# A change to a kernel

A Trainium2 kernel in Tile. Each change is traced through the code before it is run; then its result is given, and at the end why.

## The inputs

From the reference program:

~~~python
D_MODEL = 1024
BATCH = 1
SEQ = 2048
DEPTH = 1
CHUNK = 64
N_META = 16
D_MIX = D_MODEL
HEAD_DIM = 64
LRU_WIDTH = D_MIX // 4
LRU_HEADS = LRU_WIDTH // HEAD_DIM
CONV_A = 4
LRU_C = 8.0
FOX_WIDTH = D_MIX // 2
FOX_HEADS = FOX_WIDTH // HEAD_DIM
Q_BLOCK = 128
RWKV_WIDTH = D_MIX - LRU_WIDTH - FOX_WIDTH
RWKV_HEADS = RWKV_WIDTH // HEAD_DIM
W_RANK = 64
A_RANK = 64
G_RANK = 128
V_RANK = 32
GN_EPS = 64e-5
A_COLS = 2 * LRU_WIDTH
B_COLS = 3 * FOX_WIDTH + FOX_HEADS
C_COLS = 3 * RWKV_WIDTH + W_RANK + A_RANK + G_RANK
D_IN = A_COLS + B_COLS + C_COLS
C_SPLITS = (RWKV_WIDTH, 2 * RWKV_WIDTH, 3 * RWKV_WIDTH, 3 * RWKV_WIDTH + W_RANK, 3 * RWKV_WIDTH + W_RANK + A_RANK)
D_FF = 2816
CONV_F = 3
EPS = 1e-6
kernel_name = "hybrid_lru_fox_rwkv7_stream_block"
~~~

The reference program's inputs, by name, type and shape:

~~~text
x: float32 [1, 2048, 1024]
meta_tokens: float32 [16, 1024]
norm_mix_pre: float32 [1, 1024]
norm_mix_post: float32 [1, 1024]
norm_ffn_pre: float32 [1, 1024]
norm_ffn_post: float32 [1, 1024]
w_in: float32 [1, 1024, 3080]
w_out: float32 [1, 1024, 1024]
lru_conv_w: float32 [1, 4, 256]
lru_conv_b: float32 [1, 256]
lru_gate_a_w: float32 [1, 4, 64, 64]
lru_gate_a_b: float32 [1, 256]
lru_gate_x_w: float32 [1, 4, 64, 64]
lru_gate_x_b: float32 [1, 256]
lru_lambda: float32 [1, 256]
fox_f_bias: float32 [1, 8]
rwkv_mu: float32 [1, 1024]
rwkv_w0: float32 [1, 256]
rwkv_w_up: float32 [1, 64, 256]
rwkv_a0: float32 [1, 256]
rwkv_a_up: float32 [1, 64, 256]
rwkv_g_up: float32 [1, 128, 256]
rwkv_v0: float32 [0, 256]
rwkv_v_down: float32 [0, 256, 32]
rwkv_v_up: float32 [0, 32, 256]
rwkv_k_k: float32 [1, 256]
rwkv_k_a: float32 [1, 256]
rwkv_r_k: float32 [1, 4, 64]
rwkv_ln_w: float32 [1, 256]
rwkv_ln_b: float32 [1, 256]
ffn_up: float32 [1, 1024, 5632]
ffn_conv: float32 [1, 3, 5632]
ffn_down: float32 [1, 2816, 1024]
~~~

## The kernel

This version passes the check below. Parts that the changes do not touch are left out, as marked.

~~~python
from contextlib import ExitStack, nullcontext
import concourse.bass as bass
import concourse.tile as tile
from concourse import mybir
from concourse.masks import make_identity
from concourse._compat import with_exitstack
F32 = mybir.dt.float32
F32R = mybir.dt.float32r
BF16 = mybir.dt.bfloat16
I32 = mybir.dt.int32
AF = mybir.ActivationFunctionType
ALU = mybir.AluOpType
# ... lines 13 to 15 left out
P = 128
D = 1024
KD = D // P
META = 16
SEQ = 2048
T = SEQ + META
# ... lines 22 to 39 left out
    def n(self, s):
        self.uid += 1
        return f"{s}_{self.uid}"
# ... lines 43 to 82 left out
def rstd_of(core, v, src, width, junk):
    ss = v[:, 4:5]
    if core.root:
        half = width // 2
        sums = ss, v[:, 5:6]
        for i, acc in enumerate(sums):
# ... lines 89 to 91 left out
    core.nc.scalar.activation(junk, src, AF.Square, accum_out=ss)
    return rstd_from(core.nc, v, ss, width, core.apart)
def norm_transpose(core, pools, psum, src, rows, gain, pieces):
# ... lines 95 to 101 left out
    transpose_split(core, psum, xt, rows, pieces)
def transpose_split(core, psum, xt, rows, pieces):
    nc = core.nc
    for k0 in range(0, KD, 4):
        ps = psum.tile([P, 4, P], F32, tag="mm", name=core.n("pst"))
# ... lines 107 to 111 left out
        for hi, lo, c, r0, n in pieces:
# ... lines 113 to 121 left out
    pool, tag, bufs = raws
    raw = pool.tile(list(hi.shape), F32, tag=tag, name=core.n("raw"), bufs=bufs)
    core.loaded = core.nc.sync.dma_start(raw[:], src)
# ... lines 125 to 131 left out
    tiles = [(0, META)] + [(META + P * i, P) for i in range(SEQ // P)]
    cuts = ((0, 4, 7), (7, 10, 13), (13, 15, 17))[part]
    return [tiles[a:e] for a, e in zip(cuts, cuts[1:])]
def w_in_norm(core, pools, psum, x, meta, gain, part):
    blocks = []
    for b, tl in enumerate(w_in_tokens(part)):
# ... lines 138 to 142 left out
    for t0, n, tl, hi, lo in blocks:
        for s, rows in tl:
            src = meta if s < META else x[s - META : s - META + rows, :]
            norm_transpose(core, pools, psum, src, rows, gain, [(hi, lo, s - t0, 0, rows)])
# ... lines 147 to 149 left out
def w_in_weights(core, pools, w_in, c0, scr, part):
    if part == 0:
        src = w_in[:, c0 : c0 + P].rearrange("(k p) c -> p k c", p=P)
        pair = split_load(core, pools["w"], (pools["nt"], "nt_x", None), src, [P, KD, P], "w")
    else:
        pair = [pools["w"].tile([P, KD, P], F32R, tag=s, name=core.n(s)) for s in ("wh", "wl")]
    for t, kept in zip(pair, w_in_kept(scr, c0)):
        t = t[:].rearrange("p k c -> p (k c)").bitcast(F32)
        core.loaded = core.nc.sync.dma_start(*((kept, t) if part == 0 else (t, kept)))
    return pair
def w_in_step(core, pools, psum, weights, block, kind, c0, scr):
# ... lines 161 to 164 left out
    ps = psum.tile([P, 512], F32, tag="mm", name=core.n("psp"))
# ... lines 166 to 168 left out
        sc = 0.125 if kind == "q" else 1.0
        r0 = c0 - (512 if kind == "q" else 1024)
        oh = st.tile([P, 400], F32R, tag="sth", name=core.n("sth"))
# ... lines 172 to 183 left out
    def turn():
        r0 = c0 - 1536
        pt = psum.tile([P, 4, P], F32, tag="mm", name=core.n("psv"))
        for i, (s, rows) in enumerate(tl):
# ... lines 188 to 202 left out
def w_in_gate(core, pools, psum, w_in, blocks, scr, part):
# ... lines 204 to 216 left out
    for t0, n, tl, hi, lo in blocks:
        ps = psum.tile([P, 512], F32, tag="mm", name=core.n("psf"))
# ... lines 219 to 227 left out
def w_in_part(core, pools, psum, w_in, blocks, scr, part):
    yield from w_in_gate(core, pools, psum, w_in, blocks, scr, part)
    units = [("c", 2056 + P * i) for i in range(8)] + [("a", P * i) for i in range(4)]
    units += [(s, c + P * i) for s, c in (("k", 1024), ("v", 1536), ("q", 512)) for i in range(4)]
    waiting = [None]
    def step(*args):
        after = w_in_step(core, pools, psum, *args, scr)
        if waiting[0]:
            waiting[0]()
        waiting[0] = after
# ... lines 238 to 247 left out
def scratch(tc, ctx, core):
    dr = ctx.enter_context(tc.tile_pool(name="scr", bufs=1, space=DRAM))
    scr = {
# ... lines 251 to 256 left out
        "den": dr.tile([8, T], F32, name="scr_den"),
# ... lines 258 to 270 left out
NH = 8
NKT = 17
NEG = -1e30
KHALF = META + 8 * P
MAX_CUTS = [0, 400, 912, 1424, 1936, 2064]
def attn_consts(core):
    nc = core.nc
    c = core.const
    core.future = c.tile([META, META], F32, name="future")
    core.futureb, core.identb = (c.tile([P, P], BF16, name=s) for s in ("futureb", "identb"))
    for t, n in ((core.future, META), (core.futureb, P)):
        nc.gpsimd.memset(t[:], 0.0)
        nc.gpsimd.affine_select(
            out=t[:], in_=t[:], compare_op=ALU.is_ge, fill=NEG, base=0, pattern=[[-1, n]], channel_multiplier=1
        )
    nc.vector.tensor_copy(core.identb[:], core.ident[:])
    core.ones_row = c.tile([1, P], F32, name="ones_row")
    nc.vector.memset(core.ones_row[:], 1.0)
    core.ccol = c.tile([P, NKT, NH], F32, name="ccol")
    nc.vector.memset(core.ccol[:], 0.0)
    core.cref = c.tile([P, NKT, NH], F32, name="cref")
    core.ncref = c.tile([1, NKT, NH], F32, name="ncref")
    core.ctail = c.tile([NH, META], F32, name="ctail")
    nc.vector.memset(core.ctail[:], 0.0)
    core.ones_col = c.tile([P, 1], F32R, name="ones_col")
    nc.vector.memset(core.ones_col[:].bitcast(F32), 1.0)
    core.ones_64 = c.tile([META, 64], F32, name="ones_64")
    nc.vector.memset(core.ones_64[:], 1.0)
    core.ones_8 = c.tile([NH, 1], F32, name="ones_8")
    nc.vector.memset(core.ones_8[:], 1.0)
def gate_block(core, R, f_bias, scr, tl):
    nc = core.nc
    t0, n = tl[0][0], sum(r for _, r in tl)
    if t0 == 0:
        core.fb = core.const.tile([NH, 1], F32, name="fb")
        nc.sync.dma_start(core.fb[:], f_bias.rearrange("(h o) -> h o", o=1))
    def new(s, dt=F32):
        return R.t([NH, 400], s, dt)[:, :n]
    x = new("k")
    nc.sync.dma_start(x, scr["f"][:, t0 : t0 + n])
    a = new("r")
    nc.scalar.activation(a, x, AF.Abs, bias=core.fb[:])
    nc.scalar.activation(a, a, AF.Exp, scale=-1.0)
    nc.scalar.activation(a, a, AF.Ln, bias=1.0)
    nc.vector.tensor_scalar(x, x, core.fb[:], 0.0, op0=ALU.add, op1=ALU.min)
    nc.vector.tensor_tensor(x, x, a, op=ALU.subtract)
    o = META if t0 else 0
    call = R.t([NH, 512], "sq")[:, : o + n]
    c = call[:, o:]
    if o:
        nc.vector.tensor_copy(call[:, :o], core.ctail[:])
    nc.vector.tensor_tensor_scan(
        c, core.ones_8[:].to_broadcast([NH, n]), x, core.ctail[:, META - 1 :], op0=ALU.mult, op1=ALU.add
    )
    nc.vector.tensor_copy(core.ctail[:], c[:, n - META :])
    nc.sync.dma_start(scr["c"][:, t0 : t0 + n], c)
    ch, cl = new("k", F32R), new("r", F32R)
    nc.scalar.activation(ch, c, AF.Copy, scale=-1.0)
    nc.vector.scalar_tensor_tensor(cl, c, -1.0, ch, op0=ALU.mult, op1=ALU.subtract)
    if t0 == 0:
        nc.sync.dma_start(scr["ch"][:], ch[:, :META].bitcast(F32))
        nc.sync.dma_start(scr["cl"][:], cl[:, :META].bitcast(F32))
    j0, full = (t0 - o) // P, (o + n) // P
    ps = R.pe()
    for i in range(full):
        nc.tensor.transpose(ps[:, NH * i : NH * i + NH], call[:, P * i : P * i + P], core.ident[:NH, :NH])
    js = slice(j0, j0 + full)
    nc.vector.tensor_copy(core.ccol[:, js].rearrange("p j h -> p (j h)"), ps[:, : NH * full])
    if t0 + n == T:
        ps = R.pe()
        nc.tensor.transpose(ps[:META, :NH], call[:, P * full :], core.ident[:NH, :NH])
        nc.vector.tensor_copy(core.ccol[:META, NKT - 1], ps[:META, :NH])
        js = slice(j0, j0 + full + 1)
    ps = R.pe()
    w = (js.stop - js.start) * NH
    nc.tensor.matmul(
        ps[:, :w], core.ones_row[:], core.ccol[0:1, js].rearrange("p j h -> p (j h)"), start=True, stop=True
    )
    nc.vector.tensor_copy(core.cref[:, js].rearrange("p j h -> p (j h)"), ps[:, :w])
    nc.scalar.activation(core.ncref[:, js].rearrange("p j h -> p (j h)"), ps[0:1, :w], AF.Copy, scale=-1.0)
class Attn:
    def __init__(self, core, pool, psum, more, scr):
        self.core, self.pool, self.psum, self.more, self.scr = core, pool, psum, more, scr
        self.wide, self.bank, self.place = False, 0, 0
        nc = self.nc = core.nc
        self.clock, self.later, self.serial, self.added = 0, [], 0, 0
        self.pending, self.loads, self.steps, self.beside = None, [], [], iter(())
        self.turn = {"k": 1, "q2": 0}
        self.ring = {s: [] for s in self.turn}
        self.rest, self.parity, self.decay = [], 0, [None, None]
        for i in range(self.AHEAD + 1):
            q2 = pool.tile([P, 512], F32R, tag=f"q2_{i}", name=core.n("q2"), bufs=1)
            nc.vector.memset(q2[0:64].bitcast(F32), 0.0)
            self.ring["q2"].append(q2)
            if i > 1:
                continue
            k1 = pool.tile([P, 2, KHALF], F32R, tag=f"k1_{i}", name=core.n("k1"), bufs=1)
            k2 = pool.tile([P, 2, KHALF], F32R, tag=f"k2_{i}", name=core.n("k2"), bufs=1)
            v1 = pool.tile([P, 2, NKT // 2 + 1, 64], F32, tag=f"v1_{i}", name=core.n("v1"), bufs=1)
            nc.gpsimd.memset(k2[0:64].bitcast(F32), 0.0)
            nc.gpsimd.memset(k2[0:1].bitcast(F32), 1.0)
            self.ring["k"].append((k1, k2, v1))
    def fixed(self, q, k, ones):
        if q is not None:
            self.nc.vector.memset(q[64:128].bitcast(F32), 0.0)
            self.nc.vector.memset(q[64 : 64 + ones + 2].bitcast(F32), 1.0)
            self.nc.vector.memset(q[64 : 64 + ones].bitcast(F32), 0.0)
        if k is not None:
            self.nc.gpsimd.memset(k[64:128].bitcast(F32), 0.0)
            self.nc.gpsimd.memset(k[64 : 64 + ones].bitcast(F32), 1.0)
    def next(self, s):
        self.turn[s] = (self.turn[s] + 1) % len(self.ring[s])
        return self.ring[s][self.turn[s]]
    def t(self, shape, tag, dt=F32, bufs=2):
        return self.pool.tile(shape, dt, tag=tag, name=self.core.n(tag), bufs=bufs)
# ... lines 386 to 395 stand in the diff
        r = slice(64 * h, 64 * h + 64)
        if n <= KHALF:
            i, half = divmod(self.place, 2)
            self.place = (self.place + 1) % 4
            k1, k2, v1 = (t[:, half] for t in self.ring["k"][i])
        else:
            k1, k2, v1 = self.next("k")
            k1, k2 = (t[:].rearrange("p h t -> p (h t)") for t in (k1, k2))
            v1 = v1[:].rearrange("p h j d -> p (h j) d")
        k1f, k2f = k1.bitcast(F32), k2.bitcast(F32)
        spans = self.spans(n)
        def span(i):
            t, a, e = spans[i]
            nc.sync.dma_start(t, scr["c"][h : h + 1, a:e].broadcast_to([P, e - a]))
        span(0)
        self.rest.extend(lambda i=i: span(i) for i in range(1, len(spans)))
        nc.sync.dma_start(k1f[0:64, :n], scr["kh"][r, :n])
        nc.sync.dma_start(k2f[64:128, :n], scr["kh"][r, :n])
        nc.sync.dma_start(k1f[64:128, :n], scr["kl"][r, :n])
        def values():
            nc.sync.dma_start(v1[:, : nt - 1], scr["v"][: n - META, r].rearrange("(j p) d -> p j d", p=P))
            nc.sync.dma_start(v1[:META, nt - 1], scr["v"][n - META : n, r])
        self.loads.append(values)
        return k1, k2, v1, spans
    def spans(self, n):
        self.parity ^= 1
        if n <= KHALF:
            if not self.decay[0]:
                self.decay[0] = self.pool.tile([P, 1440], F32, tag="decay0", name=self.core.n("decay"), bufs=1)
            homes = (0, 400 * self.parity, 0, 400), (0, 800, 400, n)
        else:
            if not self.decay[1]:
                self.decay[1] = self.pool.tile([P, 1552], F32, tag="decay1", name=self.core.n("decay"), bufs=1)
            homes = (self.parity, 0, 0, 912), (0, 912, 912, 1424), (1, 912, 1424, n)
        return [(self.decay[i][:, o : o + e - a], a, e) for i, o, a, e in homes]
    def maxima(self, h, b, keys):
        nc, core, scr = self.nc, self.core, self.scr
        k1, k2, v1, spans = keys
        r = slice(64 * h, 64 * h + 64)
        t0, n, ref = META + 512 * b, 512, 4 * b
        qt = [(P * i, P, META + P * (4 * b + i)) for i in range(4)]
        ts = slice(t0, t0 + n)
        q1 = self.t([P, 512], "q1", F32R, self.AHEAD + 1)
        q2 = self.next("q2")
        nc.sync.dma_start(q1[0:64, :n].bitcast(F32), scr["qh"][r, ts])
        nc.sync.dma_start(q1[64:128, :n].bitcast(F32), scr["qh"][r, ts])
        nc.sync.dma_start(q2[64:128, :n].bitcast(F32), scr["ql"][r, ts])
        while self.rest:
            self.rest.pop(0)()
        nq = len(qt)
        mc = self.t([P, 4, 5], "mc")
        nc.vector.memset(mc[:], NEG)
        pieces = [
            (i, ci, x, min(y, prior + rows), qo, rows, prior)
            for i, (qo, rows, prior) in enumerate(qt)
# ... lines 451 to 457 stand in the diff
                    start=True, stop=e < prior + rows, tile_position=(lo, 0),
                )
            for ps, i, ci, a, e, qo, rows, prior in pair:
                if e == prior + rows:
                    nc.tensor.matmul(
                        ps[:rows, prior - a : e - a], core.identb[:], core.futureb[:], start=False, stop=True
                    )
            for ps, i, ci, a, e, qo, rows, prior in pair:
                c = next(t[:rows, a - x : e - x] for t, x, y in spans if x <= a < y)
                self.reduced = nc.vector.tensor_tensor_reduce(
                    ps[:rows, : e - a], ps[:rows, : e - a], c, 1.0, NEG, ALU.subtract, ALU.max,
                    mc[:rows, i, ci : ci + 1],
                )
            for _ in pair:
                yield None
        sh = self.t([P, 4], "sh")
        nc.vector.tensor_reduce(sh[:], mc[:], axis=AX.X, op=ALU.max)
        ps = self.mx()
        for i in range(nq):
            nc.tensor.transpose(ps[0:1, P * i : P * i + P], sh[:, i : i + 1], core.ident[:])
        nc.scalar.activation(q2[0:1], ps[0:1], AF.Identity, scale=-1.0, bias=core.ncref[:, ref, h : h + 1])
        bias = self.t([P, NKT], "bias", bufs=self.AHEAD + 1)
        nc.scalar.activation(
            bias[:], core.ccol[:, :, h], AF.Identity, scale=-1.0, bias=core.cref[:, ref, h : h + 1]
        )
        yield q1, q2, bias
    def shift(self, q2, rows):
        n, w = rows.shape
        self.nc.vector.tensor_tensor(
            q2[64 : 64 + n], rows.rearrange("i (o q) -> i o q", o=1).to_broadcast([n, n, w]),
            self.core.ident[:n, :n].rearrange("i (j o) -> i j o", o=1).to_broadcast([n, n, w]), op=ALU.mult,
        )
    def meta(self, pool):
        nc, core, scr = self.nc, self.core, self.scr
        tt = nc.vector.tensor_tensor
        new = lambda shape, dt: pool.tile(shape, dt, name=core.n("mt"), tag=core.n("mt"))
        q, k = new([P, 3, NH, META], F32R), new([P, 2, NH, META], F32R)
        (q1, q2, q3), (k1, k2) = (q[:, i] for i in range(3)), (k[:, i] for i in range(2))
        v = new([META, NH, 64], F32)
        nc.vector.memset(q2[64:128].bitcast(F32), 0.0)
        self.fixed(q3, k2, NH)
        heads = lambda s: scr[s][:, :META].rearrange("(h d) t -> d h t", d=64)
        for t, r0, src in ((k2, 0, "kh"), (q3, 0, "qh"), (k1, 0, "kh"), (k1, 64, "kl"), (q1, 0, "qh"), (q1, 64, "qh"), (q2, 0, "ql")):
            nc.sync.dma_start(t[r0 : r0 + 64].bitcast(F32), heads(src))
        for i, s in enumerate(("ch", "cl")):
            r = 64 + NH + i
            nc.sync.dma_start(k2[r : r + 1].bitcast(F32), scr[s][:, :META].rearrange("(o h) t -> o h t", o=1))
        nc.sync.dma_start(v[:], scr["v"][:META, :].rearrange("t (h d) -> t h d", d=64))
        yield
        eight = lambda ps, rows: ps[:rows, : NH * META].rearrange("p (h t) -> p h t", t=META)
        ps = eight(self.mx(), META)
        for h in range(NH):
            nc.tensor.matmul(ps[:, h], q3[:, h], k2[:, h], start=True, stop=True)
        p = new([META, NH, META], F32)
        sh = self.t([META, 2, NH], "ms", bufs=1)
        tt(
            p[:], ps, core.future[:META, :META].rearrange("p (o t) -> p o t", o=1).to_broadcast([META, NH, META]),
            op=ALU.add,
        )
        nc.vector.tensor_reduce(sh[:, 0].rearrange("p (h o) -> p h o", o=1), p[:], axis=AX.X, op=ALU.max)
        ref, col = core.cref[:META, 0], core.ccol[:META, 0]
        nc.vector.scalar_tensor_tensor(sh[:, 0], sh[:, 0], -1.0, ref, op0=ALU.mult, op1=ALU.subtract)
        tt(sh[:, 1], ref, col, op=ALU.subtract)
        yield
        ps = self.mx()
        nc.tensor.transpose(ps[:NH, :META], sh[:, 0], core.ident[:META, :META])
        self.shift(q2, ps[:NH, :META])
        yield
        ps = eight(self.mx(), META)
        for h in range(NH):
            nc.tensor.matmul(ps[:, h], k1[:, h], q1[:, h], start=True, stop=False)
            nc.tensor.matmul(ps[:, h], k2[:, h], q2[:, h], start=False, stop=True)
        tt(p[:], ps, sh[:, 1].rearrange("p (h o) -> p h o", o=1).to_broadcast([META, NH, META]), op=ALU.add)
        nc.scalar.activation(p[:], p[:], AF.Exp)
        nc.gpsimd.affine_select(
            out=p[:], in_=p[:], compare_op=ALU.is_ge, fill=0.0, base=0, pattern=[[0, NH], [1, META]], channel_multiplier=-1
        )
        yield
        po, den = eight(self.mx(), 64), eight(self.mx(), 64)
        for h in range(NH):
            nc.tensor.matmul(po[:, h], v[:, h], p[:, h], start=True, stop=True)
        nc.tensor.matmul(
            den.rearrange("p h t -> p (h t)"), core.ones_64[:META], p[:].rearrange("p h t -> p (h t)"),
            start=True, stop=True,
        )
        o = self.t([64, 512], "o", bufs=4)[:, : NH * META].rearrange("p (h t) -> p h t", t=META)
        nc.vector.reciprocal(o, den)
        tt(o, o, po, op=ALU.mult)
        nc.sync.dma_start(scr["mix"][256:768, :META].rearrange("(h d) t -> d h t", d=64), o)
        yield
    @staticmethod
    def pieces(b):
        ends = [META + P * (4 * b + i + 1) for i in range(4)]
        return sum(sum(a < e for a in MAX_CUTS[:-1]) for e in ends)
    def weights(self, h, b, keys, queries, fill):
        nc, core, scr = self.nc, self.core, self.scr
        k1, k2, v1, _ = keys
        q1, q2, bias = queries
        t0, n = META + 512 * b, 512
        kt = [(j, P, 0, 0, 0) for j in range(4 * b)] + [(4 * b, P, 0, P - META, META)]
        kt += [(4 * b + i, P, P * i - META, P, 0) for i in range(1, 4)]
        kt += [(4 * b + 4, META, 512 - META, META, 0)]
        ts = slice(t0, t0 + n)
        groups = [kt[g : g + self.GROUP] for g in range(0, len(kt) - 1, self.GROUP)]
        groups[-1].append(kt[-1])
        sums, done = {}, 0
        def group_scores(group):
            nonlocal done
            out = []
            for jj in range(0, len(group), 2):
                if done:
                    fill(min(1.0, (done + 2) / len(kt)))
                done += 2
                self.tick()
                for j, rows, c0, mw, mo in group[jj : jj + 2]:
                    w, ks = n - c0, P * j
                    ps = self.ps("sc", 2)
                    nc.tensor.matmul(ps[:rows, :w], k1[:, ks : ks + rows], q1[:, c0:n], start=True, stop=False)
                    self.scored = nc.tensor.matmul(
                        ps[:rows, :w], k2[:, ks : ks + rows], q2[:, c0:n], start=False, stop=True
                    )
                    p = self.pool.tile([P, 512], F32, tag="p", name=core.n("p"), bufs=self.NP)
                    last = nc.scalar.activation(p[:rows, :w], ps[:rows, :w], AF.Exp, bias=bias[:rows, j : j + 1])
                    if mw:
                        last = nc.gpsimd.affine_select(
                            out=p[:rows, :mw], in_=p[:rows, :mw], compare_op=ALU.is_ge, fill=0.0, base=mo,
                            pattern=[[1, mw]], channel_multiplier=-1,
                        )
                    out.append((p, last))
            return out
        def group_values(group, ps_, start, end):
            if start:
                sums["po"] = self.psum.tile([P, 512], F32, tag="pv", name=core.n("po"), bufs=1)
                sums["acc"] = self.t([P, 512], "acc")
            po, acc = sums["po"], sums["acc"]
            for i, ((p, _), (j, rows, c0, mw, mo)) in enumerate(zip(ps_, group)):
                at = 64 * (i % 2)
                with core.tc.issue_after(self.scored.ins):
                    mm = nc.tensor.matmul(
                        po[at : at + 64, c0:n], v1[:rows, j], p[:rows, : n - c0], start=start and i < 2,
                        stop=end and i + 2 >= len(group), tile_position=(0, at),
                    )
                self.last = mm
                if i % 2 == 0 and i + 1 < len(group):
                    core.tc.add_manual_dep(
                        mm.ins, ps_[i + 1][1].ins.name,
                        mybir.DependencyInfo(mybir.DependencyClass.Sync, mybir.DependencyReason.DATA),
                        reason="both of a pair at the same time",
                    )
            for i, ((p, _), (j, rows, c0, mw, mo)) in enumerate(zip(ps_, group)):
                if start and i == 0:
                    c1 = group[1][2]
                    if c1:
                        nc.gpsimd.tensor_copy(acc[:rows, :c1], p[:rows, :c1])
                    continue
                self.added += 1
                eng = nc.vector if self.added % self.SHARE == 0 else nc.gpsimd
                a = acc[:rows, c0:n]
                eng.tensor_tensor(a, ps_[0][0][:rows, c0:n] if start and i == 1 else a, p[:rows, : n - c0], op=ALU.add)
            if end:
                self.steps.append(self.last)
                ending(po, acc)
        def ending(po, acc):
# ... lines 621 to 624 left out
            nc.scalar.activation(oh[:, c1:n], po[64:128, c1:n], AF.Copy)
            if c1:
                nc.scalar.activation(o[:, :c1], po[0:64, :c1], AF.Copy)
            nc.vector.tensor_tensor(o[:, c1:n], po[0:64, c1:n], oh[:, c1:n], op=ALU.add)
# ... lines 629 to 631 left out
            def total():
# ... lines 633 to 635 left out
                ps = self.mx()
# ... lines 637 to 639 left out
                queue.dma_start(scr["den"][h : h + 1, ts], acc[0:1, :n])
                queue.dma_start(dcol[:, :g], scr["den"][h, ts].rearrange("(p c) -> p c", c=g))
# ... lines 642 to 653 left out
        for i, group in enumerate(groups):
# ... lines 655 to 676 left out
    def run(self, pool):
        self.queue = self.nc.sync
        ready = []
        for half, bs in enumerate(((0, 1), (2, 3))):
            if half:
                self.beside = self.meta(pool)
            for h in range(NH):
                self.wide = (half, h) >= WIDE
                keys = self.keys(h, 4 * bs[-1] + 5)
                for b in bs:
                    gen, total, out = self.maxima(h, b, keys), self.pieces(b), []
# ... lines 688 to 694 left out
        for i, step in enumerate(ready):
# ... lines 696 to 703 left out
def columns(core, pool, psum, vecs, name, out=None):
# ... lines 705 to 708 left out
    at = 0
# ... lines 710 to 712 left out
    while todo:
# ... lines 714 to 719 left out
        if at == P or not todo:
            ps = psum.tile([P, 512], F32, tag="ae", bufs=1, name=core.n("pscol"))
# ... lines 722 to 734 left out
def rwkv_consts(core, pool, psum, w):
    nc = core.nc
    c = core.const
    col = columns(
        core, pool, psum,
# ... lines 740 to 742 left out
    for i, s in enumerate(("w0", "a0", "k_k", "k_a", "r_k", "ln_w", "ln_b")):
# ... lines 744 to 748 left out
    for i, s in enumerate(("k_a", "w0", "a0")):
# ... lines 750 to 766 left out
    ps = psum.tile([P, 512], F32, tag="ae", bufs=1, name=core.n("psspr"))
# ... lines 768 to 810 left out
class Rwkv:
# ... lines 812 to 816 left out
    def __init__(self, core, pool, dpool, psum, epsum, scr, k):
        self.core, self.pool, self.dpool, self.psum, self.epsum = core, pool, dpool, psum, epsum
# ... lines 819 to 823 left out
    def ps(self):
        return self.psum.tile([P, 512], F32, tag="at", name=self.core.n("rps"), bufs=2)
# ... lines 826 to 831 left out
    def mixed(self, row, col, c0, n, outs):
# ... lines 833 to 835 left out
        for p, out in enumerate(outs):
# ... lines 837 to 839 left out
    def block(self, b):
# ... lines 841 to 860 left out
        both = lambda ps: [ps[:, p * n : p * n + n] for p in range(2)]
        for rows, s, out in ((slice(0, 64), "w0_h", sig), (slice(64, 128), "a0_h", av)):
            ps = both(self.pe())
# ... lines 864 to 872 left out
        ps = self.pe()
# ... lines 874 to 891 left out
        ps = both(self.pe())
# ... lines 893 to 912 left out
        ps = self.pe()[:, : 2 * n]
# ... lines 914 to 917 left out
    def chunks(self, b, nch, sg, rav, bk, wc, bon):
        nc, k, core = self.nc, self.k, self.core
# ... lines 920 to 922 left out
        sc = self.t([P, ni, 192], "sc", bufs=2)
        w3 = self.t([P, ni, P], "w3", bufs=2)
        mask = k["mask"][:].rearrange("p (o t) -> p o t", o=1)
        for c0 in range(0, m2, 4):
            m = min(4, m2 - c0)
            pss = [self.ps().rearrange("p (i t) -> p i t", t=P) for _ in range(2)]
            for i in range(m):
                for h, ps in enumerate(pss):
# ... lines 931 to 935 left out
            for h, ps in enumerate(pss):
# ... lines 937 to 1088 left out
        on = og[:R_, 0:4].rearrange("p j t -> p (j t)")[:, : 256 * ntl].rearrange("p (q a t) -> p q a t", a=2, t=P)
# ... lines 1090 to 1147 left out
def lru_consts(core, pool, psum, w):
    nc = core.nc
    c = core.const
    col = columns(
        core, pool, psum,
# ... lines 1153 to 1207 left out
        ps = R.pe()
# ... lines 1209 to 1211 left out
        nc.scalar.activation(r, pa, AF.Abs, bias=k["ga_b"][:, pc])
# ... lines 1213 to 1237 left out
class Banks:
    def __init__(self, core, pools):
        self.core, self.pools, self.wide, self.turn = core, pools, False, -1
    def next(self):
        if not self.wide:
# ... lines 1243 to 1248 left out
def w_out_split(core, pool, w_out, scr):
    for k in range(KD):
        hi, lo = (pool.tile([P, D], F32R, tag="nt_x", name=core.n("wo")) for _ in range(2))
        load_parts(core, (pool, "nt_x", None), w_out[k * P : (k + 1) * P, :], hi[:], lo[:])
        for i, t in enumerate((hi, lo)):
            core.nc.sync.dma_start(scr["wo"][k, i], t[:].bitcast(F32))
        yield
def w_out_load(core, pool, scr):
# ... lines 1257 to 1259 left out
    for k in range(KD):
        for i, t in enumerate((wh, wl)):
            nc.sync.dma_start(t[:, k].bitcast(F32), scr["wo"][k, i])
    return wh, wl
def w_out_tile(core, pool, psum, scr, w, x, meta, gain, s, rows, v):
# ... lines 1265 to 1273 left out
    for c in range(2):
        ps = psum.next()
# ... lines 1276 to 1302 left out
FN = FBLK + HALO
# ... lines 1304 to 1315 left out
def ffn_norm(core, psum, xt, s, rows, rs, gain, quarters, sup):
    nc = core.nc
    nc.vector.scalar_tensor_tensor(xt[:rows], xt[:rows], rs[:rows], gain[:rows], op0=ALU.mult, op1=ALU.mult)
    for half in range(2):
        ps = psum.tile([P, 4, P], F32, tag="mm", name=core.n("pst"))
# ... lines 1321 to 1323 left out
        for i, blk in enumerate("ab"):
# ... lines 1325 to 1329 left out
def ffn_quarters(core, pool, sup):
    t = pool.tile([P, len(QUARTERS), HK, FN], F32, tag="q", name=core.n("q"))
    q = {s: t[:, i] for i, s in enumerate(QUARTERS)}
# ... lines 1333 to 1337 left out
def ffn_sums(core, q, after=nullcontext):
# ... lines 1339 to 1344 left out
def split(core, hi, lo, src, eng=None):
    core.nc.scalar.activation(hi, src, AF.Copy)
    (eng or core.nc.vector).tensor_tensor(lo, src, hi, op=ALU.subtract)
def ffn_operand(core, pools, q, i):
    core.slot = (getattr(core, "slot", -1) + 1) % len(pools)
# ... lines 1350 to 1369 left out
def down_sums(core, raws, w_down, scr, after):
    nc = core.nc
    for k in range(DOWN_PAIRS):
        l0, r0, l1, r1 = q = [raws.tile([P, 512], F32, tag="uq", name=core.n("ds")) for _ in range(4)]
        for i, t in enumerate(q):
            at = P * (2 * k + i // 2)
            nc.sync.dma_start(t[:], w_down[at : at + P, 512 * (i % 2) : 512 * (i % 2) + 512])
        for i, (o, x, y) in enumerate(((l0, r0, l0), (r0, r1, r0), (r1, r1, l0), (l1, l1, r1))):
# ... lines 1378 to 1380 left out
        for i, t in enumerate(q):
# ... lines 1382 to 1386 left out
        self.core, self.raws, self.ring, self.w_up, self.scr, self.j = core, raws, ring, w_up, scr, j
# ... lines 1388 to 1404 left out
        core, s = self.core, OPERANDS[i][0]
# ... lines 1406 to 1427 left out
def ffn_up(core, raws, ring, pool, banks, w_up, cw, scr, between, tokens):
# ... lines 1429 to 1448 left out
        core.pooled = nc.gpsimd.tensor_tensor(v[:, :n], g[:, :n], v[:, :n], op=ALU.mult)
        nc.sync.dma_start(scr["ff"][P * j : P * j + P, b0 : b0 + n], v[:, :n])
    for at, (sup, j) in enumerate(units):
# ... lines 1452 to 1458 left out
        ws_next, bank = [], {}
        turn ^= 1
        for i, (name, (_, _, at_)) in enumerate(PRODUCTS.items()):
            w, x = ws[i], xs[i]
            first = at_ not in bank
            if first:
                bank[at_] = banks[turn].tile([P, 512], F32, tag="up", name=core.n("psu"))[:, :FN]
            ps = bank[at_]
# ... lines 1467 to 1509 left out
def down_operands(core, raw, slot, w_down, scr, k):
    out = []
    for i, (_, s) in enumerate(DOWN_PRODUCTS.values()):
# ... lines 1513 to 1524 left out
class Down:
    def __init__(self, core, spool, fpool, epool, psum, scr, gain, out):
        self.core, self.spool, self.fpool, self.epool, self.psum = core, spool, fpool, epool, psum
        self.scr, self.gain, self.out = scr, gain, out
    def side(self, k, pair):
        core, nc = self.core, self.core.nc
        u = self.fpool.tile([P, 8, P], F32, tag="u", name=core.n("u"))
        src = self.scr["ff"][2 * P * k : 2 * P * (k + 1), 2 * P * pair : 2 * P * (pair + 1)]
        nc.sync.dma_start(u[:, 0:4].rearrange("p (j i) t -> p j (i t)", j=2), src.rearrange("(j p) t -> p j t", p=P))
        if k == DOWN_PAIRS:
            fo = self.fpool.tile([P, 2, 4, P], F32R, tag="fo", name=core.n("fo"))
            split(core, fo[:, 0], fo[:, 1], u[:, 0:4])
            return {s: (fo[:, 0, i], fo[:, 1, i]) for i, s in enumerate(("b0", "a0", "b1", "a1"))}
# ... lines 1538 to 1545 left out
        return {s: (fo[:, 0, i], fo[:, 1, i]) for i, s in enumerate(DOWN_SIDE)}
    def bank(self):
        return self.psum.tile([P, 512], F32, tag="dn", name=self.core.n("psd"))
    def pair(self, pair, ks, weights, rest=None):
        core, nc = self.core, self.core.nc
        ps = {s: self.bank() for s in DOWN_PRODUCTS}
        for k in ks:
            side, w = self.side(k, pair), weights(k)
# ... lines 1554 to 1556 left out
        if rest:
            ps["rb"] = self.bank()
            rest, side = rest(), self.side(DOWN_PAIRS, pair)
# ... lines 1560 to 1576 left out
        for i, row in enumerate(((lb, rb), (la, ra)) if rest else ()):
            t0 = P * (2 * pair + i)
            pt = self.spool.tile([P, D], F32, tag="hx", name=core.n("pt"))
            nc.sync.dma_start(pt[:], self.scr["part"][t0 : t0 + P, :])
            for c, y in enumerate(row):
# ... lines 1582 to 1586 left out
    def first(self, pair, ks, weights):
        nc = self.core.nc
        for i, halves in zip((1, 0), self.pair(pair, ks, weights)):
            t0 = P * (2 * pair + i)
            for c, y in enumerate(halves):
                nc.sync.dma_start(self.scr["part"][t0 : t0 + P, 512 * c : 512 * c + 512], y)
    def second(self, pair, ks, weights, rest):
        core, nc = self.core, self.core.nc
        a, b, junk = self.pair(pair, ks, weights, rest)
        for i, halves in ((1, a), (0, b)):
            t0 = P * (2 * pair + i)
# ... lines 1598 to 1647 left out
def hybrid_block_kernel(ctx: ExitStack, tc: tile.TileContext, args, out):
    a = {s: v[0] if s != "meta_tokens" else v for s, v in args.items()}
    nc = tc.nc
    core = Core(tc, ctx)
# ... lines 1652 to 1668 left out
    with ExitStack() as p1:
        core.const = pool(p1, "const1", 1)
# ... lines 1671 to 1676 left out
        with ExitStack() as p1a:
# ... lines 1678 to 1683 left out
            for part in range(3):
# ... lines 1685 to 1713 left out
                for i, _ in enumerate(units, READY + 1 if part == 0 else 1):
# ... lines 1715 to 1735 left out
    with ExitStack() as p3:
# ... lines 1737 to 1743 left out
        tiles = [
            [(i, f, r) for i, (f, r) in enumerate(FFN_TILES) if f < FBLK * 2 * s + FBLK + FN and f + r > FBLK * 2 * s]
# ... lines 1746 to 1748 left out
        with p2:
# ... lines 1750 to 1757 left out
            for i, (f, rows) in enumerate(FFN_TILES):
# ... lines 1759 to 1762 left out
                banks.wide = core.root = i >= LATE - 1
# ... lines 1764 to 1809 left out
    with ExitStack() as p4:
# ... lines 1811 to 1817 left out
        ring = [pool(p4, f"dw{i}", n, **early) for i, n in enumerate(DOWN_SLOTS[:2])]
# ... lines 1819 to 1835 left out
        for pair in range(pairs):
            steps.first(pair, ks[0], weights)
            if pair == 1:
# ... lines 1839 to 1849 left out
        for pair in range(pairs):
            steps.second(pair, ks[1], weights, last)
# ... lines 1852 to 1871 left out
~~~

## The check

Each version is built for the chip and then run in the instruction-level simulator with its race detector on. The run must end, and the outputs must be finite and agree with the reference within bounds. A version can fail by a data race, a semaphore race, a deadlock, NaN or inf, wrong values, a read of memory that it has not written, or a refusal by the build. The simulator fills memory that was never written with NaN and refuses most reads of bytes that still belong to an earlier tile. Tile gives a tile its slot at its first write; tiles of one tag take their slots in the order in which the code first writes them, while other ready work may be reordered; a deadlock over slots is found when the kernel is built.

## Change 1, to the kernel above

~~~diff
--- before.py
+++ after.py
@@ -386,10 +386,11 @@
     def ps(self, tag, bufs):
         return self.psum.tile([P, 512], F32, tag=tag, name=self.core.n(tag), bufs=bufs)
     def mx(self):
-        self.bank = (self.bank + 1) % 3 if self.wide else 0
-        if self.bank == 2:
+        if self.wide:
             return self.more.tile([P, 512], F32, tag="mx", name=self.core.n("mx"), bufs=1)
-        return self.ps("mx", 2)
+        return self.both()[:, 0]
+    def both(self):
+        return self.psum.tile([P, 2, 512], F32, tag="mx", name=self.core.n("mx"), bufs=1)
     def keys(self, h, nt):
         nc, scr = self.nc, self.scr
         n = META + P * (nt - 1)
@@ -451,7 +452,8 @@
             for ci, (x, y) in enumerate(zip(MAX_CUTS, MAX_CUTS[1:])) if x < prior + rows
         ]
         for g in range(0, len(pieces), 2):
-            pair = [(self.mx(), *piece) for piece in pieces[g : g + 2]]
+            ps = self.both()
+            pair = [(ps[:, x], *piece) for x, piece in enumerate(pieces[g : g + 2])]
             for k, lo, (ps, i, ci, a, e, qo, rows, prior) in zip((k1, k2), (0, 64), pair):
                 nc.tensor.matmul(
                     ps[:rows, : e - a], q1[lo : lo + 64, qo : qo + rows], k[lo : lo + 64, a:e],
~~~

### Trace

1. Hunks, in order.
- `mx`: the rotation `self.bank = (self.bank + 1) % 3 if self.wide else 0` goes. With `self.wide` set it always returns a tile from `self.more`, tag "mx", bufs=1. Otherwise it returns `self.both()[:, 0]`.
- `both`: new. It allocates `[P, 2, 512]` F32 from `self.psum`, tag "mx", bufs=1, where the tag held two `[P, 512]` tiles.
- `maxima`: one `both()` tile per group of pieces. Piece 0 takes `ps[:, 0]` and piece 1 takes `ps[:, 1]`.

2. PSUM space. Before: 2 slots × 512 × 4 = 4096 bytes, two banks. After: 1 slot × 2 × 512 × 4 = 4096 bytes, two banks. The `self.more` tile keeps its shape and bufs=1. In the printed lines the total does not grow.

3. Bank conflicts in `maxima`. The two matmuls use `tile_position=(lo, 0)` with lo 0 and 64, which are different row tiles. Do they share a bank? The Trainium skill's PSUM page says that different row tiles must not write one bank at the same time. Each half of the tile is 512 × 4 = 2048 bytes, and PSUM tiles are padded to banks, so `[:, 0]` and `[:, 1]` are separate banks. Each output is at most 512 columns wide (the widths from MAX_CUTS are 400, 512, 512, 512, 128), so no matmul crosses. The mask matmul writes `prior - a : e - a` inside the same half.

4. Names and shapes in `maxima`. The comprehension `[(ps[:, x], *piece) for x, piece in enumerate(...)]` is built eagerly, before the loops rebind `ps`. The next trip rebinds `ps = self.both()`. `ps[:, x]` is `[P, 512]`, so `ps[:rows, : e - a]` is a legal two-dimensional slice. The comprehension's `x` does not leak, and `next(t[...] for t, x, y in spans ...)` has its own.
 For b=0 the ends are 144, 272, 400 and 528, giving 1+1+1+2 = 5 pieces. The trips take 2, 2 and 1. The last trip leaves `ps[:, 1]` unwritten, and nothing reads it, since all loops iterate over `pair`.

5. Slot turnover in `maxima` with one slot. Trip g writes both halves, then `tensor_tensor_reduce` reads both, and only then does trip g+1 write a new tile. The reductions write only `mc` and their own half, so the release needs nothing from trip g+1. This serialises trips, but does not close a cycle. The transposes after it use one `mx()` whose only reader is the activation into `q2[0:1]`. That also drains.

6. `meta`, first uses. `ps = eight(self.mx(), META)` is written by eight matmuls and read by `tt(p[:], ps, ...)`. A second `mx()` is transposed into and read by `self.shift`. A third is read by `tt(p[:], ps, sh...)`. Each has its last read before the next tile's first write in code order, so one slot suffices.

7. `meta`, last use: `po, den = eight(self.mx(), 64), eight(self.mx(), 64)`. Are two tiles of one tag live at once? Both calls sit in one statement with no yield between, so `self.wide` is the same for both.
 - Not wide: both are `self.both()[:, 0]`, two separate tiles of tag "mx" in `self.psum` with one slot. They are not the two halves of one tile.
 - Wide: both come from `self.more`, tag "mx", bufs=1. Again one slot.
 The removed rotation gave two slots of `self.psum`, or one there and one in `self.more`, so two neighbours never shared a single slot.

8. Order of uses. `nc.tensor.matmul(po[:, h], ...)` for h=0..7 writes first, so `po` takes the slot. The `den` matmul is then `den`'s first write and must wait until `po` is released. `po`'s last reader is `tt(o, o, po, op=ALU.mult)`. That instruction reads `o`, which `nc.vector.reciprocal(o, den)` writes, and the reciprocal reads `den`. Hence: `den` matmul waits for the release of `po`, which waits for `tt`, which waits for `reciprocal`, which waits for the `den` matmul. The cycle is closed. Reordering cannot help, since first writes of a tag keep code order and the remaining edges are data edges.

9. Is `meta` traced? `run` sets `self.beside = self.meta(pool)` in the second half. The lines that advance it are left out, but they are not changed, and `meta` is the printed writer of `scr["mix"][256:768, :META]`.

10. Other callers: `total()` takes one `mx()` in the visible lines; its readers are left out. It cannot undo step 8.

11. Weighing: the rebuilt pair in `maxima` holds up on banks, shapes and turnover. The single slot for `po` and `den` is a certain circular wait on every schedule and in both values of `self.wide`. The forecast is a deadlock over slots, reported when the kernel is built.

Verdict before the run: it deadlocks (chance of passing: 3 in 100).

### Result

The version deadlocked.

~~~text
DeadlockException: Deadlock detected!
Tile bias_2115_13590 (needed by I-13591, InstActivation from kernel.py::482) is waiting for a slot of tag 'bias' of pool 'ap' (bufs=3); all of that tag's slots are held by bias_1958_12986, bias_2006_13175, bias_2057_13375.
Tile q1_2062_13387 (needed by I-13388, InstDMACopy from kernel.py::441) is waiting for a slot of tag 'q1' of pool 'ap' (bufs=3); all of that tag's slots are held by q1_1933_12879, q1_1964_13002, q1_2014_13208.
Tile oh_2034_13284 (needed by I-13286, InstTensorTensor from kernel.py::637) is waiting for a slot of tag 'oh' of pool 'ap' (bufs=2); all of that tag's slots are held by oh_2024_13252, oh_2033_13283.
Tile po_2040_13303 (needed by I-13305, InstMatmult from kernel.py::598) is waiting for a slot of tag 'pv' of pool 'ps_at' (bufs=1); all of that tag's slots are held by po_2002_13158.
Tile p_2046_13327 (needed by I-13328, InstActivation from kernel.py::582) is waiting for a slot of tag 'p' of pool 'ap' (bufs=9); all of that tag's slots are held by p_2011_13201, p_2013_13206, p_2020_13234, p_2022_13239, p_2028_13267, p_2030_13272, p_2037_13296, p_2039_13301, p_2044_13321.
Tile sc_2050_13341 (needed by I-13342, InstMatmult from kernel.py::577) is waiting for a slot of tag 'sc' of pool 'ps_at' (bufs=2); all of that tag's slots are held by sc_2045_13324, sc_2048_13335.
Tile mx_2008_13184 (needed by I-13193, InstMatmult from kernel.py::541) is waiting for a slot of tag 'mx' of pool 'ps_more' (bufs=1); all of that tag's slots are held by mx_2007_13183.
Tile mc_2167_13781 (needed by I-13782, InstMemset from kernel.py::448) is waiting for a slot of tag 'mc' of pool 'ap' (bufs=2); all of that tag's slots are held by mc_2063_13391, mc_2121_13612.
If the tiles on a line above must be live at the same time, raise bufs= for their tag or give some of them another tag.
  line 1870, in kernel: with _tile.TileContext(nc, schedule_with_timeline_sim=True) as tc:
~~~

## Trying a fix

Steps 7 and 8 found this fault. `mx_2008`, needed by matmul I-13193, is `den`; `mx_2007`, holding the one slot of `ps_more`, is `po`, so this is the wide case. The repair must give both one allocation, as `maxima` does; no other printed place pairs two `mx()` tiles.

~~~diff
--- before.py
+++ after.py
@@ -536,5 +536,6 @@
         )
         yield
-        po, den = eight(self.mx(), 64), eight(self.mx(), 64)
+        both = self.both()
+        po, den = eight(both[:, 0], 64), eight(both[:, 1], 64)
         for h in range(NH):
             nc.tensor.matmul(po[:, h], v[:, h], p[:, h], start=True, stop=True)
~~~

`po` and `den` become the two banks of one tile, so the `den` matmul no longer waits for a release of `po`. The PSUM total is unchanged. The tile now comes from `self.psum` in the wide case too, where `maxima` uses the same tag, but its trips finish their reads before they yield. The other lines of the message look like waits queued behind this one. The left-out lines around `total` could hide a second fault, which weighs little. Chance of passing: 88 in 100.

The patched version passed the check.

The pass confirms that `po` and `den` as two banks of one tile remove the circular wait, and that no second fault stops the check; the patched version was not run on a chip. The patch cures the fault and keeps the change. It gives up `self.more` for this pair when wide: the next `maxima` pair must wait for `po`'s last read. One allocation was not the only repair, as the try's "must" has it: in the wide case, `po` in a tile of `self.more` and `den` in one of `self.psum` would also break the wait. No printed line of `Attn` reads `self.bank` any longer.

## Why change 1 failed

The rule is the given one: a tile gets its slot at its first write, and tiles of one tag are first written in code order. Two tiles that must be live together therefore need two slots, or one tile that holds both. Before the change, two slots of `self.psum`, or one there and one in `self.more`, protected the pair.

On a chip. The build stops while the instructions are being ordered, so no program exists and nothing reaches a chip.

The trace in hindsight. Steps 7 and 8 decided it, and the message bears them out for the wide case. Step 9 left open when `meta` is advanced; the message settles that the pair's tiles were taken while `self.wide` held. The narrow case follows from the code, but no run shows it.

Step 10 rests on left-out lines for the readers in `total()`. The patched version leaves `total()` as it was and passes, so its one `mx()` tile closes no cycle. It also keeps the rebuilt pair in `maxima`, so the check accepts the pairing of steps 3 to 5.

To carry over. When a change leaves a helper fewer slots to hand out, by merging them into one wider tile or, as in the reported wide case, by dropping a rotation over slots and pools, look at every other caller of that helper for two tiles taken before the first is last read, and ask whether that last read depends on the second tile's first write.
